# A change to a kernel

A Trainium2 kernel in raw Bass. Each change is traced through the code before it is run; then its result is given, and at the end why.

## The inputs

From the reference program:

~~~python
D_MODEL = 1024
BATCH = 1
SEQ = 256
DEPTH = 4
N_MIXERS = 4
HEAD_DIM = 64
RMS_EPS = 1e-6
NEG_INF = -1e30
TINY = 1e-30
Q_BLOCK = 128
A_HEADS = D_MODEL // HEAD_DIM
A_KV_HEADS = A_HEADS // 4
A_GROUP = A_HEADS // A_KV_HEADS
A_CMP_BLOCK = 32
A_CMP_STRIDE = 16
A_CMP_HIDDEN = 4 * HEAD_DIM
A_SEL_BLOCK = 64
A_SEL_TOPK = 16
A_WINDOW = 512
A_Q_BLOCK = 64
A_FORCE_BONUS = 1e3
A_SPLITS = (A_HEADS * HEAD_DIM,) + (A_KV_HEADS * HEAD_DIM,) * 6 + (3 * A_HEADS, D_MODEL)
A_IN = sum(A_SPLITS)
B_HEADS = D_MODEL // (2 * HEAD_DIM)
B_IN = 4 * D_MODEL
C_PATTERNS = ((128, 1), (512, 4), (2048, 16))
C_GROUPS = 3
C_HEADS = 4
C_V_DIM = D_MODEL // C_HEADS
C_Q_BLOCK = 64
C_IN = 2 * C_GROUPS * C_HEADS * HEAD_DIM + 2 * D_MODEL
D_HEADS = D_MODEL // HEAD_DIM
D_IN = 4 * D_MODEL
DEPTH_2 = 1
GRID_W = 64
NA_HEADS = 8
NA_HEAD_DIM = 64
NA_WIN_ROWS_MAX = 8
NA_WIN_COLS = 16
NA_WIDTH = NA_HEADS * NA_HEAD_DIM
MLA_HEADS = 8
MLA_Q_RANK = 256
MLA_KV_RANK = 128
MLA_NOPE_DIM = 64
def setup_inputs(seed=0):
    out = dict(first_inputs(seed))
    for name, value in second_inputs(seed + 1).items():
        if name != "x":
            out[name + "_2"] = value
    return out
def setup_inputs(seed=0):
    import zlib
    import numpy as np
    out = dict(_drawn_inputs(seed))
    spreads = {}
    factors = {'a_cmp_pos_k': 3.764,
     'b_lambda': 3.749,
     'b_sub_gain': 3.378,
     'b_ada_2': 4.562,
     'g_norm1_2': 8.0,
     'w_in_2': 3.036,
     'g_na_q_2': 8.0,
     'g_na_k_2': 8.0,
     'na_rpb_2': 8.0,
     'g_q_lat_2': 8.0,
     'w_uq_2': 8.0,
     'g_kv_lat_2': 8.0,
     'w_ukv_2': 4.933,
     'g_mla_q_2': 8.0,
     'g_mla_k_2': 8.0,
     'w_proj_na_2': 4.07,
     'w_proj_mla_2': 4.943,
     'w_out_2': 3.256,
     'g_norm2_2': 32.714,
     'e_bias_2': 12.843}
    for name, (base, spread) in spreads.items():
        noise = np.random.default_rng([zlib.crc32(name.encode()), seed]).standard_normal(out[name].shape)
        drawn = base * np.exp(spread * noise) if base else spread * noise
        out[name] = jnp.asarray(drawn.astype(out[name].dtype))
    for name, factor in factors.items():
        out[name] = (out[name] * factor).astype(out[name].dtype)
    return out
~~~

## The kernel

This version passes the check below. Parts that the changes do not touch are left out, as marked.

~~~python
import math
import numpy as np
import concourse.bass as bass
from concourse import mybir
from contextlib import ExitStack
S, D, P, T = 256, 1024, 128, 2
DC = D // P
HD = 64
RING = 3
SLOT = 4096
N_CMP, CMP_L, CMP_ST = 15, 32, 16
A_COLS = dict(q=0, kc=1024, vc=1280, ks=1536, vs=1792, kw=2048, vw=2304, gl=2560, z=2608)
# ... lines 13 to 21 left out
for _n, _w in (("pre", 4 * DC), ("g1", DC), ("g2", DC), ("c", DC), ("naq", 1), ("nak", 1), ("qlat", 2),
# ... lines 23 to 58 left out
    before = (p < q).astype(np.float32)
# ... lines 60 to 72 left out
def build(nc, A, out):
# ... lines 74 to 80 left out
    with ctx:
        def sb(name, *shape, dt=f32, stack=ctx):
            return stack.enter_context(nc.sbuf_tensor(name, [shape[0], int(np.prod(shape[1:]))], dt))
# ... lines 84 to 89 left out
        u_ = sb("u", P, T * D)
        V_ = sb("V", P, T * D)
        mod = sb("mod", P, 6 * D)
        w2_ = sb("w2", P, 4 * 64)
# ... lines 94 to 99 left out
        with ExitStack() as layers:
            uT_ = sb("uT", P, DC * S, stack=layers)
# ... lines 102 to 107 left out
            z_ = sb("z", P, T * D, stack=layers)
            gpost = sb("gpost", P, D, stack=layers)
        with ExitStack() as projections:
            uTl_ = sb("input_low", P, DC * S, dt=f32r, stack=projections)
            uTh_ = sb("input_high", P, DC * S, dt=f32r, stack=projections)
# ... lines 113 to 115 left out
        sb("over_uT", P, DC * S)
# ... lines 117 to 133 left out
        u = u_[:, :].rearrange("p (t n) -> p t n", t=T)
# ... lines 135 to 137 left out
        z = z_[:, :].rearrange("p (t n) -> p t n", t=T)
# ... lines 139 to 141 left out
        w2 = w2_[:, :].rearrange("p (v c n) -> p v c n", v=2, c=2)
        def small(a, n):
            return sm[:, a:a + n]
        ssq, lnv, rstd = small(0, 16), small(16, 16), small(32, 16)
# ... lines 146 to 172 left out
        o_done = sem("o_done")
        dch, ach, pch, pech = sem("dve_chain"), sem("act_chain"), sem("pool_chain"), sem("pe_chain")
        s_sq = sem("ready_for_rstd")
        s_rstd = sem("act_result")
        s_ms, s_hs, s_root = sem("mean_squares_ready"), sem("head_squares_ready"), sem("inverse_roots_ready")
        s_u = sem("u_ready")
        s_uT = sem("uT_ready")
        s_qkv = sem("qkv_ready")
# ... lines 181 to 243 left out
            def up(self, name, by=1):
                self.n[name] = self.n.get(name, 0) + by
                return self.n[name]
# ... lines 247 to 254 left out
            def link(self, ins):
                self.tick(ins)
                self.own()
# ... lines 258 to 273 left out
        UA, UB, UC, UN, UM = [], [], [], [], []
        for br in range(2):
            for hp in range(8):
                UA.append([head(QK[64 * i:64 * i + 64, hp, :], QK[64 * i:64 * i + 64, 8 + 4 * br + hp // 2, :],
                                16 + 16 * br + 2 * hp + i, (256 * br + 64 * (hp // 2), 64), 2 * hp + i) for i in range(2)])
        for hh in range(8):
            UB.append([head(QK[64 * i:64 * i + 64, hh, :], QK[64 * i:64 * i + 64, 8 + hh, :],
                            2 * hh + i, (128 * hh, 128), 2 * hh + i) for i in range(2)])
        for x in (0, 2, 4, 1, 3, 5):
            UC.append([head(QK[64 * i:64 * i + 64, x, :], QK[64 * i:64 * i + 64, 6 + x, :],
                            2 * x + i, (256 * ((2 * x + i) % 4), 256), 2 * x + i) for i in range(2)])
        for x in range(4):
            UN.append([head(QK[64 * i:64 * i + 64, x, :], QK[64 * i:64 * i + 64, 4 + x, :],
# ... lines 287 to 338 left out
        def cols(ap, a, n):
            return [(0, 8 * n, ap[:, a:a + n].rearrange("(c p) n -> p c n", p=P), n)]
        aw, bw, cw, dw, ew = A["a_w_in"][0], A["b_w_in"][0], A["c_w_in"][0], A["d_w_in"][0], A["w_in_2"][0]
        MOD = [cols(A["w_ada_2"][0], 512 * j, 512) for j in range(12)]
        LA = [cols(aw, c, n) for c, n in ((1024, 512), (0, 512), (512, 512), (2608, 512), (2560, 48), (3120, 512), (1536, 512), (2048, 512))]
        LA_CMP = [[(0, SLOT, A["a_cmp_w1_k"][0].rearrange("(c p) n -> p c n", p=P), 256)]]
        LB = [cols(bw, 512 * j, 512) for j in (6, 7, 4, 0, 1, 2, 3, 5)]
        LC = [cols(cw, 512 * j, 512) for j in (5, 6, 3, 0, 1, 2, 4)]
        LD = [cols(dw, 512 * j, 512) for j in (6, 7, 4, 0, 1, 2, 3, 5)]
        LE = [cols(ew, 1536, 416)] + [cols(ew, 512 * j, 512) for j in range(3)] + [cols(ew, 1952 + 512 * j, 512) for j in range(4)]
        LE_UP = [[(0, 1536, A["w_uq_2"][0].rearrange("(c p) n -> p c n", p=P), 768),
                  (1536, 1024, A["w_ukv_2"][0].rearrange("(c p) n -> p c n", p=P), 1024)]]
        LE_PROJ = [[(0, SLOT, A[n][0].rearrange("(c p) n -> p c n", p=P), 1024)] for n in ("w_proj_na_2", "w_proj_mla_2")]
        def outw(ap):
            return [cols(ap, 512 * j, 512) for j in range(2)]
# ... lines 354 to 364 stand in the diff
            return stream
        def closing(w_out):
            a, b = outw(w_out)
# ... lines 368 to 383 stand in the diff
        STREAM += [(None, 1, 0)]
# ... lines 385 to 393 stand in the diff
        SPLITS, at, fills, loaded = [], 0, 0, [0] * RING
        for loads, f, _ in STREAM:
            fills += f
            if loads is not None:
                loaded[at % RING] += 16 * len(loads)
                if any(loads is x for x in LA + LB + LC + LD + LE):
                    SPLITS.append((at % RING, loaded[at % RING], fills, loads[0][1]))
                at += 1
        FIRST = [sum(len(x) for x in (LA, LB, LC, LD)[:i]) for i in range(5)]
        GAINS = [lambda k, i=i: (pc("pre", i * DC + k), None) for i in range(4)] + [lambda k: (gs[:, k:k + 1], modc[:, k:k + 1])]
        block = ctx.enter_context(nc.Block())
        @block.sync
        def _(sp):
            sp.dma_start(h[:, :, :], A["x"][0].rearrange("(t p) n -> p t n", p=P)).then_inc(s_h, 16)
            n, fills, done_at, halves = 0, 0, [], 0
            for loads, f, ahead in STREAM:
                fills += f
                if loads is None:
# ... lines 412 to 415 left out
                if loads is LE[1]:
# ... lines 417 to 428 left out
                halves += ahead is HALF
                done_at.append((s_oa, halves) if ahead is HALF else (acc_done, fills + ahead))
# ... lines 431 to 474 left out
        def _(pe):
# ... lines 476 to 510 left out
            CH = [(128 * k, 128) for k in range(DC)]
            def tile_transposes(src, releaser="td"):
                for t in range(T):
                    pe.wait_ge(s_u, c.up("u"))
                    for k in range(0, DC, 4):
# ... lines 516 to 521 left out
            def mm_T(bank, w2_, col, n=256):
                for f in range(n // 128):
                    k = 0
                    for d in range(DC):
                        for y, x in PARTS:
                            last = nc.tensor.matmul(bank[:, 256 * f:256 * f + 256],
                                                    w2_[x][:, d, col + 128 * f:col + 128 * f + 128], in2[y][:, d, :],
                                                    start=(k == 0), stop=(k == 3 * DC - 1))
                            k += 1
                return last
            def mm_P(out_, w2_, t, col, n):
                k = 0
                for d in range(DC):
                    for x, y in PARTS:
                        last = nc.tensor.matmul(out_, in2[x][:, d, 128 * t:128 * t + 128], w2_[y][:, d, col:col + n],
                                                start=(k == 0), stop=(k == 3 * DC - 1))
                        k += 1
                return last
            def mm_R(out_, w, t, col, n, lhs=None, kc=DC):
                for d in range(kc):
                    last = nc.tensor.matmul(out_, uT[:, (lhs or 0) + d, 128 * t:128 * t + 128], w[:, d, col:col + n],
# ... lines 543 to 558 left out
                else:
                    mm_P(a[:, 0:n], w, 0, 0, n)
                    last = mm_P(b[:, 0:n], w, 1, 0, n)
                last.then_inc(acc_done, 1)
            def norm_in():
                for t in tile_transposes(u):
                    pass
                pe.wait_ge(s_uT, c.up("uT", 2))
            def one_tile(src, t):
                for k in range(0, DC, 4):
                    b = tr("td")
                    for j in range(4):
                        last = nc.tensor.transpose(b[:, 128 * j:128 * j + 128], src[:, t, 128 * (k + j):128 * (k + j) + 128], ident[:, :])
                    last.then_inc(tr_done, 1)
            def split_block(n):
                i = c.w % RING
# ... lines 575 to 583 stand in the diff
                        last = nc.tensor.matmul(out_, in2[x][:, d, 128 * t:128 * t + 128], w2_[y][:, d, 0:n],
                                                start=(k == 0), stop=(k == 3 * DC - 1))
                        k += 1
                return last
            def opening(n=512, n_=512):
                lows, w = split_block(n)
# ... lines 590 to 600 stand in the diff
            def modulation():
                w = slot()[:, :].rearrange("p (c n) -> p c n", n=512)
                a, _b = acc("d")
                for d in range(DC):
                    g = 32 * (d % 4)
                    last = nc.tensor.matmul(a[g:g + 32, :], last_bc(siluc[:, d:d + 1], 32)[:, 0, :], w[:, d, :],
                                            start=(d < 4), stop=(d >= 4))
                last.then_inc(acc_done, 1)
            def scores(un, nk0, releaser="d"):
                a, b = acc(releaser)
                for x, bk in ((un[0], a), (un[1], b)):
                    nc.tensor.matmul(bk[:, 0:256], x["q"][:, 128:256], x["k"][:, 0:256], start=True, stop=True)
                    last = nc.tensor.matmul(bk[:, 256:256 + nk0], x["q"][:, 0:128], x["k"][:, 0:nk0],
                                            start=True, stop=True)
                last.then_inc(acc_done, 1)
            def head_values(blocks, x, buf, dv, ready):
# ... lines 617 to 625 left out
            def attention(units, blocks, dv, last_block, more_at, mods_after=()):
                nk0 = 128 if blocks is CAUSAL else 256
                probs = probs_causal if blocks is CAUSAL else probs_full
                pe.wait_ge(s_qkv, c.up("qkv"))
                ready = {}
                def unit_scores(un):
                    scores(un, nk0, "a" if un[0]["b"] is None else "d")
                def probs_T(n):
                    pe.wait_ge(s_p, c.up("p"))
                    for i in range(2):
                        at = c.tr % 2
                        b = tr("ta" if on_act(n, i) else "td")
                        for k, (qt, kb) in enumerate(blocks):
                            last = nc.tensor.transpose(b[:, 128 * k:128 * k + 128],
                                                       probs[:, n % 2, qt, i, 128 * kb:128 * kb + 128], ident[:, :])
                        last.then_inc(tr_done, 1)
                        ready[n, i] = prev["tr", at]
# ... lines 643 to 654 stand in the diff
                    probs_T(n)
                    if n >= 1:
                        values(n - 1, units[n - 1])
                values(len(units) - 1, units[-1])
            def joint_attention(mods_after):
                pe.wait_ge(s_qkv, c.up("qkv"))
                ready = {}
                def probs_T(h):
                    pe.wait_ge(s_add, h + 1)
                    c.up("p")
                    at = c.tr % 2
                    b = tr("ta")
                    for k, (qt, kb) in enumerate(CAUSAL):
                        x = (0 if qt else 256) + 128 * kb
                        last = nc.tensor.transpose(b[:, 128 * k:128 * k + 128], Pj[h // 2][0][:, h % 2, x:x + 128], ident[:, :])
                    last.then_inc(tr_done, 1)
                    ready[h] = prev["tr", at]
                scores(UC[0], 128)
                proj("RR")
                pe.wait_ge(s_qkv, c.up("qkv"))
                for n in range(6):
                    if n + 1 < 6:
                        scores(UC[n + 1], 128)
                    if n in mods_after:
                        modulation()
                pe.wait_ge(s_qkv, c.up("qkv"))
# ... lines 681 to 685 left out
            def project_out(src):
                w = [slot()[:, :].rearrange("p (c n) -> p c n", n=512) for _ in range(2)]
                for t in range(T):
                    pe.wait_ge(s_u, c.up("u"))
                    one_tile(src, t)
                for t in range(T):
# ... lines 692 to 698 left out
                    for d in range(DC):
                        if d == DC // 2:
                            pe.wait_ge(s_u, c.up("u"))
                            one_tile(u, 0)
                        last = nc.tensor.matmul(b[:, :], uT[:, d, 128 * t:128 * t + 128], w[1][:, d, :],
                                                start=(d == 0), stop=(d == DC - 1))
                    last.then_inc(acc_done, 1)
            def columns():
                a, _b = acc("d")
                for k, base in enumerate((0, D, 3 * D, 4 * D)):
                    for d in range(DC):
# ... lines 710 to 777 left out
            attention(UA, CAUSAL, 64, "TR", (8,), MODS_A)
# ... lines 779 to 782 left out
            attention(UB, CAUSAL, 128, "RR", (1, 4), MODS_B)
# ... lines 784 to 787 left out
            joint_attention(MODS_C)
# ... lines 789 to 793 left out
            pe.wait_ge(s_qkv, c.up("qkv", 3))
# ... lines 795 to 847 left out
            pe.wait_ge(s_u, c.up("u"))
# ... lines 849 to 871 left out
            pe.wait_ge(s_u, c.up("u"))
# ... lines 873 to 877 left out
            attention(UN + UM, FULL, 64, "RR", (4,))
# ... lines 879 to 901 left out
            pe.wait_ge(s_u, c.up("u"))
            one_tile(u, 1)
# ... lines 904 to 909 left out
            def shared_gate_up(t, chunks):
                for d in chunks:
                    last = nc.tensor.matmul(banks[t][:, :], uT[:, d, 128 * t:128 * t + 128], shg[:, d, :],
                                            start=(d == 0), stop=(d == DC - 1))
                if d == DC - 1:
# ... lines 915 to 923 left out
            def gate_up(j, b, chunks):
                for d in chunks:
                    for i in range(2):
                        last = nc.tensor.matmul(hid_bank[CAP * i:CAP * i + CAP, :], xg[:, d, 128 * j + CAP * i:128 * j + CAP * i + CAP],
                                                guv[b][i][:, d, :], start=(d == 0), stop=(d == DC - 1))
                if d == DC // 2 - 1:
                    last.then_inc(gu_free[0], 1)
                if d == DC - 1:
# ... lines 932 to 956 left out
            shared_gate_up(0, range(DC))
# ... lines 958 to 968 left out
            shared_gate_up(1, range(DC // 2))
# ... lines 970 to 975 left out
            shared_gate_up(1, range(DC // 2, DC))
# ... lines 977 to 1004 left out
            def step(g, j, b, loads, iteration, first=False):
# ... lines 1006 to 1010 left out
                gate_up(j, b, range(2, DC // 2))
                pe.wait_ge(gu_in[b][1], loads * 32)
                gate_up(j, b, range(DC // 2, DC))
# ... lines 1014 to 1044 left out
        def _(act):
# ... lines 1046 to 1056 left out
            def funcs(kind, *args):
                act.wait_ge(s_sq, c.up("sq"))
                kind(*args)
            def do_exp(dst, src, scale):
                nc.scalar.activation(dst, src, ACT.Exp, scale=scale).then_inc(s_rstd, 1)
            def do_sigmoid(dst, src, scale=1.0):
# ... lines 1063 to 1066 left out
            def opening_square(t, scratch=QK_):
                act.wait_ge(s_sq, c.up("sq"))
# ... lines 1069 to 1073 left out
            def input_high(layer, t):
                for k in range(0, DC, 4):
# ... lines 1076 to 1078 left out
                    for j in range(4):
                        x, y = in2[0][:, k + j, 128 * t:128 * t + 128], b[:, 128 * j:128 * j + 128]
                        gain, shift = GAINS[layer](k + j)
                        last = nc.scalar.activation(x, y, ACT.Copy, scale=gain) if shift is None else \
# ... lines 1083 to 1104 left out
            def z_silu(n):
                w_high(3)
                funcs(do_sigmoid, u[:, :, :], z[:, :, :])
# ... lines 1108 to 1112 left out
            def attention(units, blocks, load=None, at=0, after=None):
                nb = 128 * len(blocks)
                probs = probs_causal if blocks is CAUSAL else probs_full
                def exps(n, un):
                    act.wait_ge(s_mx, c.up("mx"))
                    job = un[0]["job"]
                    pair = (acc_M + n - len(UN)) % 2
                    for qt in (1, 0):
                        nk = 256 if (qt or blocks is FULL) else 128
                        for i in range(2):
                            x = probs[:, n % 2, qt, i, 0:nk]
                            y = x if un[0]["b"] is not None else banks[2 * pair + i][:, 256 - 256 * qt:512 - 256 * qt]
                            last = nc.scalar.activation(x, y, ACT.Exp, bias=nm[:, qt, job + i:job + i + 1],
                                                        scale=-1.0 if blocks is CAUSAL else 1.0, accum_out=rs[:, qt, job + i:job + i + 1])
                    last.then_inc(s_p, 1)
                    c.up("p")
                    if un[0]["b"] is None:
                        act.wait_ge(s_p, c.n["p"])
                        act.sem_inc(free["a", pair], 1)
# ... lines 1132 to 1139 left out
                exps(0, units[0])
                for n in range(len(units)):
                    if load is not None and n == at:
                        load()
                    evac(n)
                    if n + 1 < len(units):
                        exps(n + 1, units[n + 1])
                    if after is not None:
                        after(n)
# ... lines 1149 to 1174 left out
            def conditioning():
                funcs(do_sigmoid, siluc[:, 0:8], siluc[:, 8:16])
                act.wait_ge(s_sq, c.up("sq"))
                me.link(nc.scalar.activation(sinr, sinr, ACT.Sin))
                nc.scalar.activation(cosr, cosr, ACT.Sin).then_inc(s_rstd, 1)
            for t in range(T):
                opening_square(t)
            act.wait_ge(s_const, 32)
            input_high(0, 0)
            w_high()
            input_high(0, 1)
            late_consts()
            gp(0)
            w_high(4)
            funcs(do_sigmoid, gelu_t[0:124, :], gelu_t[0:124, :], 1.5957691216057308)
            w_high(2)
# ... lines 1191 to 1199 stand in the diff
                act.wait_ge(s_mz, 1)
                act.dma_start(mod[0:1, :], A["b_ada_2"]).then_inc(s_row, 16)
            attention(UA, CAUSAL, load_mod, 3)
            next_layer(0)
            z_silu(len(LB))
            gp(1)
            funcs(do_exp, lamc[:, 0:2], lamc[:, 0:2], 1.0)
            o_before = c.o
            def squares_behind(n):
                if n >= 2:
                    sub_squares([n - 2], o_before)
            attention(UB, CAUSAL, after=squares_behind)
            sub_squares([6, 7], o_before)
            act.wait_ge(s_sub, 16)
            next_layer(1)
            z_silu(len(LC))
# ... lines 1216 to 1237 left out
            funcs(do_sigmoid, z[:, :, :], z[:, :, :])
            funcs(do_sigmoid, u[:, :, 0:512], u[:, :, 0:512])
            c.tr += 14
            attention(UN + UM, FULL)
            funcs(do_sigmoid, u[:, :, 512:1024], u[:, :, 512:1024])
# ... lines 1243 to 1248 left out
            act.wait_ge(s_sq, c.up("sq"))
# ... lines 1250 to 1291 left out
        def _(pool):
# ... lines 1293 to 1303 left out
            def tile_roots(tiles=range(T)):
                for t in tiles:
# ... lines 1306 to 1308 left out
                    nc.gpsimd.tensor_tensor(rstd[:, x], lnv[:, x], powc, ALU.pow).then_inc(s_root, 1)
            def head_roots(*parts):
# ... lines 1311 to 1315 left out
                nc.gpsimd.tensor_tensor(rstd[:, a:a + n], lnv[:, a:a + n], last_bc(powc[:, 0], n), ALU.pow).then_inc(s_root, 1)
# ... lines 1317 to 1325 left out
            for first, n, seen in ((0, 6, 12), (8, 6, 12), (6, 2, 14), (14, 2, 16)):
                pool.wait_ge(s_sub, seen)
                me.link(nc.gpsimd.tensor_scalar(lnv[:, first:first + n], ssq[:, first:first + n], 1.0 / 128, EPS, ALU.mult, ALU.add))
                nc.gpsimd.tensor_tensor(rstd[:, first:first + n], lnv[:, first:first + n], last_bc(powc[:, 0], n), ALU.pow)\
# ... lines 1330 to 1353 left out
        def _(dve):
# ... lines 1355 to 1366 left out
            def act_does():
                dve.wait_ge(s_rstd, c.up("rstd"))
            def roots():
                dve.wait_ge(s_root, c.up("root"))
            def tr_in(dst, n, gains):
                for k in range(0, n, 2):
                    dve.wait_ge(tr_done, c.tr + 1)
                    b = banks[4 + c.tr % 2]
                    for j in range(min(2, n - k)):
                        w, s1, s2, op = gains(k + j)
                        last = v.tensor_scalar(dst[0:w, k + j, :], b[0:w, 256 * j:256 * j + 256], s1, s2, ALU.mult, op) \
                            if s2 is not None else v.tensor_scalar(dst[0:w, k + j, :], b[0:w, 256 * j:256 * j + 256], s1, None, ALU.mult)
# ... lines 1379 to 1384 left out
            def uT_ready():
                tr_own()
                dve.sem_inc(s_uT, 1)
            def tile_in(dst, t, gains=None, ready=uT_ready):
                for k in range(0, DC, 4):
                    dve.wait_ge(tr_done, c.tr + 1)
                    b = banks[4 + c.tr % 2]
                    if gains is None:
                        last = v.tensor_copy(dst[:, k:k + 4, 128 * t:128 * t + 128], b.rearrange("p (j s) -> p j s", j=4))
                    else:
                        for j in range(4):
                            _w, s1, s2, op = gains(k + j)
                            x, y = dst[:, k + j, 128 * t:128 * t + 128], b[:, 128 * j:128 * j + 128]
                            last = v.tensor_scalar(x, y, s1, s2, ALU.mult, op) if s2 is not None else \
# ... lines 1399 to 1413 left out
            def next_low():
                if c.n["split"] not in FIRST[1:] + [len(SPLITS)]:
                    w_low()
            def plain(k):
                return P, 1.0, None, None
            def norm_out(t):
                roots()
                v.tensor_scalar(u[:, t, :], h[:, t, :], rstd[:, t:t + 1], None, ALU.mult).then_inc(s_u, 1)
            def input_low(layer, t):
                for k in range(0, DC, 4):
# ... lines 1424 to 1426 left out
                    for j in range(4):
                        gain, shift = GAINS[layer](k + j)
                        if shift is None:
# ... lines 1430 to 1436 left out
                    if shift is not None:
# ... lines 1438 to 1440 left out
                if shift is None:
# ... lines 1442 to 1444 left out
                dve.sem_inc(s_uT, 1)
            def evac(dst0, dst1, n=512, scale=None):
                a, b, f = acc_in()
                for dst, x in ((dst0, a), (dst1, b)):
                    last = v.tensor_copy(dst, x[:, 0:n]) if scale is None else \
                        v.tensor_scalar(dst, x[:, 0:n], scale, None, ALU.mult)
                last.then_inc(f, 1)
                next_low()
            def flat(ap):
                return ap.rearrange("p a b -> p (a b)")
            def silu_z():
                own_acc()
                dve.sem_inc(s_sq, 1)
            def silu_end():
                act_does()
                link(v.tensor_tensor(z_[:, :], z_[:, :], u_[:, :], ALU.mult))
# ... lines 1461 to 1477 left out
            def attention(units, blocks, put, over, last_block, mods_after=()):
                nb = 128 * len(blocks)
                probs = probs_causal if blocks is CAUSAL else probs_full
                def soft(n, un):
                    if c.tr > 0:
                        dve.wait_ge(tr_done, c.tr)
                    job, bi = un[0]["job"], un[0]["b"]
                    if bi is None:
                        c.acc += 1
                        dve.wait_ge(acc_done, c.acc)
                        pair = acc_pair().rearrange("p (i k) -> p i k", i=2)
                        v.tensor_reduce(nm[:, 1, job:job + 2], pair[:, :, 0:256], AX.X, ALU.max, negate=True)
                        v.tensor_reduce(nm[:, 0, job:job + 2], pair[:, :, 256:512], AX.X, ALU.max, negate=True).then_inc(s_mx, 1)
                        return
                    a, b, f = acc_in()
                    if blocks is CAUSAL:
                        scores_max(acc_pair(), lambda qt, i: probs[:, n % 2, qt, i, 0:256 if qt else 128], bi, job).then_inc(f, 1)
                        own_acc()
                        dve.sem_inc(s_mx, 1)
                        return
                    pair = acc_pair().rearrange("p (i k) -> p i k", i=2)
                    d1, d0 = probs[:, n % 2, 1, :, :], probs[:, n % 2, 0, :, :]
                    for x, y, qt in ((d1, pair[:, :, 0:256], 1), (d0, pair[:, :, 256:512], 0)):
                        for i in range(2):
                            r3 = na_bias[qt][:, bi + i, :].rearrange("p (r c) -> p r c", c=64)
                            rev = bass.AP(r3.tensor, r3.offset + 63, [r3.ap[0], [64, 4], [-1, 64]])
                            last = v.tensor_tensor(x[:, i, :].rearrange("p (r c) -> p r c", c=64),
                                                   y[:, i, :].rearrange("p (r c) -> p r c", c=64), rev, ALU.add)
                    last.then_inc(f, 1)
                    own_acc()
                    v.tensor_reduce(nm[:, 1, job:job + 2], d1, AX.X, ALU.max, negate=True)
                    v.tensor_reduce(nm[:, 0, job:job + 2], d0, AX.X, ALU.max, negate=True).then_inc(s_mx, 1)
                def probs_T(n):
                    if not on_act(n, 1):
                        dve.wait_ge(tr_done, c.tr + 2)
                        i = (c.tr + 1) % 2
                        v.tensor_copy(probsT[:, 2 * (n % 2) + 1, 0:nb], banks[4 + i][:, 0:nb]).then_inc(free["td", i], 1)
                        c.up(("td", i))
                    c.tr += 2
                def coefficients(un):
                    job = un[0]["job"]
                    dve.wait_ge(s_p, c.up("p"))
                    x = cf[:, :, job:job + 2]
                    link(v.reciprocal(x, rs[:, :, job:job + 2]))
                    if over is not None:
                        tick(v.tensor_tensor(x, x, over(job), ALU.mult))
                def values(un):
                    own()
# ... lines 1526 to 1534 stand in the diff
                    probs_T(n)
                    if n >= 1:
                        coefficients(units[n - 1])
                        values(units[n - 1])
                coefficients(units[-1])
                if blocks is CAUSAL:
                    dve.sem_inc(s_attn, 1)
                values(units[-1])
                own_o()
            def joint_attention(mods_after):
                def soft(n):
                    a, b, f = acc_in()
                    hp, g = n // 3, n % 3
                    scores_max(acc_pair(), lambda qt, i: Pj[hp][g][:, i, 0:256] if qt else Pj[hp][g][:, i, 256:384],
                               UC[n][0]["b"], UC[n][0]["job"]).then_inc(f, 1)
                    if g == 2:
                        own_acc()
                        v.tensor_reduce(top[:, :, 2 * hp:2 * hp + 2], nm_j[:, :, 2 * hp:2 * hp + 2, :], AX.X, ALU.min).then_inc(s_mx, 1)
                soft(0)
                last_values()
                for n in range(6):
                    if n + 1 < 6:
                        soft(n + 1)
                    if n in mods_after:
                        mods(1)
                dve.sem_inc(s_attn, 1)
# ... lines 1561 to 1580 left out
            def mods(n):
# ... lines 1582 to 1587 left out
            def project_out(i, combine=None):
                for t in range(T):
                    if combine is not None:
                        combine(t)
                    dve.sem_inc(s_u, 1)
# ... lines 1593 to 1596 left out
                for t in range(T):
# ... lines 1598 to 1600 left out
                    v.scalar_tensor_tensor(u[:, t, :], psum[:, 1024 * pair:1024 * pair + 1024], rstd[:, t:t + 1],
                                           gpost[:, :], ALU.mult, ALU.mult).then_inc(f, 1)
                    own_acc()
                    v.tensor_tensor(h[:, t, :], h[:, t, :], u[:, t, :], ALU.add).then_inc(s_sq, 1)
# ... lines 1605 to 1610 left out
            def head_sums(x, nh, width, tmp=QK_):
# ... lines 1612 to 1616 left out
                dve.sem_inc(s_hs, 1)
            def head_scale(x, nh, width):
                roots()
                for t in range(T):
                    xt = x[:, t, 0:nh * width].rearrange("p (a b) -> p a b", a=nh)
                    tick(v.tensor_tensor(xt, xt, last_bc(rstd[:, nh * t:nh * t + nh], width), ALU.mult))
# ... lines 1623 to 1629 left out
            for _ in range(T):
                dve.sem_inc(s_sq, 1)
            def conditioning():
                cpar = par[:, PC["c"][0]:PC["c"][1]]
                dve.wait_ge(s_cc, 16)
                v.tensor_copy(siluc[:, 8:16], cpar).then_inc(s_sq, 1)
                act_does()
                link(v.tensor_tensor(siluc[:, 0:8], siluc[:, 0:8], cpar, ALU.mult))
                dve.sem_inc(s_u, 1)
# ... lines 1639 to 1650 left out
                for dst, shift in ((sinr, 0.0), (cosr, 0.25)):
                    link(v.tensor_scalar(turn, ang, 1.0 / two_pi, shift, ALU.mult, ALU.add))
                    link(v.tensor_scalar(turn, turn, magic, None, ALU.add))
                    link(v.tensor_scalar(turn, turn, magic, None, ALU.subtract))
                    link(v.scalar_tensor_tensor(dst, turn, -c1, ang, ALU.mult, ALU.add))
                    link(v.scalar_tensor_tensor(dst, turn, -c2, dst, ALU.mult, ALU.add))
                    link(v.scalar_tensor_tensor(dst, turn, -c3, dst, ALU.mult, ALU.add))
                    if shift:
                        link(v.tensor_scalar(dst, dst, math.pi / 2, None, ALU.add))
                    link(v.tensor_scalar(dst, dst, 3.1415925, -3.1415925, ALU.min, ALU.max))
                dve.sem_inc(s_sq, 1)
                act_does()
            for t in range(T):
                norm_out(t)
            input_low(0, 0)
# ... lines 1666 to 1672 stand in the diff
                    for r2 in range(2):
# ... lines 1674 to 1680 stand in the diff
                for r in range(2):
                    v.tensor_copy(Xc[0:64, vi, r:r + 3:2, :], y[64 * r:64 * r + 64, :, :])
                    last = v.tensor_copy(Xc[64:128, vi, r:r + 3:2, 0:255], y[64 * r:64 * r + 64, :, 1:256])
            last.then_inc(f, 1)
            own_acc()
            next_low()
            for vi, n in enumerate(("posk", "posv")):
                x = Xc[:, vi, :, :]
                shifted = bass.AP(x.tensor, x.offset, [x.ap[0], [2, 16], [256, 4], [16, 15]])
                p_ = par[:, PC[n][0]:PC[n][0] + 16]
                at = bass.AP(p_.tensor, p_.offset, [p_.ap[0], [1, 16], [0, 4], [0, 15]])
                last = v.tensor_tensor(Xp[:, vi, :, :].rearrange("p l (g n) -> p l g n", g=4), shifted, at, ALU.add)
            last.then_inc(s_xp, 1)
            for j in range(2):
                evac(flat(QK[:, 4 * j:4 * j + 2, :]), flat(QK[:, 4 * j + 2:4 * j + 4, :]), scale=0.125)
# ... lines 1696 to 1703 left out
            v.tensor_tensor(gt, gt, gx, ALU.mult).then_inc(s_sq, 1)
# ... lines 1705 to 1710 left out
                .then_inc(free["td", k], 1)
            c.up(("td", k))
            c.tr += 1
            evac(gate[:, 0, 0:48], gate[:, 1, 0:48], n=48)
            own_acc()
            dve.sem_inc(s_sq, 1)
            a, b, f = acc_in()
            dve.wait_ge(s_id, 3)
            for r in range(2):
                v.tensor_copy(kcT[64 * r:64 * r + 64, 0:60], a[0:64, 0:60])
            for r in range(4):
                last = v.tensor_copy(vd[32 * r:32 * r + 15, :, 64 * r:64 * r + 64], b[0:15, 0:256].rearrange("p (g n) -> p g n", g=4))
            last.then_inc(f, 1)
            own_acc()
            dve.sem_inc(s_hid, 1)
# ... lines 1726 to 1731 stand in the diff
            for t in range(T):
                for r, bk in ((0, a), (1, b)):
                    last = v.tensor_tensor(pc_[:, t, r:16:2, 0:15],
                                           bk[:, 128 * t:128 * t + 128].rearrange("p (h n) -> p h n", n=16)[:, :, 0:15],
                                           cbias[:, t, r:16:2, :], ALU.add)
            last.then_inc(f, 1)
            own_acc()
            for t in range(T):
                link(v.tensor_reduce(ssq, pc_[:, t, :, 0:15], AX.X, ALU.max))
                v.tensor_tensor(pc_[:, t, :, 0:15], pc_[:, t, :, 0:15], last_bc(ssq, 15), ALU.subtract).then_inc(s_sq, 1)
                act_does()
                link(v.tensor_tensor(pc_[:, t, :, 0:15], pc_[:, t, :, 0:15], mid_bc(cmask[:, t, :], 16), ALU.mult))
                link(v.tensor_reduce(ssq, pc_[:, t, :, 0:15], AX.X, ALU.add))
                link(v.tensor_scalar(ssq, ssq, 1e-30, None, ALU.max))
# ... lines 1746 to 1762 stand in the diff
                                       bank.rearrange("p (t j d) -> p t j d", t=2, j=4), last_bc(gate[:, :, 4 * g:4 * g + 4], 64), ALU.mult)
            def put_A(x, bank):
                hh = x["job"] % 16
                if x["job"] < 32:
                    dve.wait_ge(*written[hh // 4])
                else:
                    dve.wait_ge(free["o", hh % 2], c.n["o", hh % 2] - 8)
                for t in range(T):
                    y = u[:, t, 64 * hh:64 * hh + 64]
                    last = v.scalar_tensor_tensor(y, bank[:, 64 * t:64 * t + 64], cf[:, t, x["job"]:x["job"] + 1], y, ALU.mult, ALU.add)
# ... lines 1773 to 1778 stand in the diff
                own_acc()
                dve.sem_inc(s_qkv, 1)
            attention(UA, CAUSAL, put_A, lambda job: gate[:, :, job:job + 2], second_branch, MODS_A)
            def combine_A(t):
                link(v.tensor_tensor(u[:, t, :], u[:, t, :], z[:, t, :], ALU.mult))
            project_out(0, combine_A)
            def qkv(blocks, nq, early, after_silu=None):
                for j in range(2):
                    evac(z[:, 0, 512 * j:512 * j + 512], z[:, 1, 512 * j:512 * j + 512])
                silu_z()
                evac(V[:, 0, 0:512], V[:, 1, 0:512])
                for j in range(blocks):
                    a, b, f = acc_in()
                    for x, t0 in ((a, 4 * j), (b, 4 * j + 2)):
                        for y in range(2):
# ... lines 1794 to 1796 left out
                    if j in (early, blocks - 1):
                        own_acc()
                        dve.sem_inc(s_qkv, 1)
                    next_low()
                    if j == 0:
                        silu_end()
                        if after_silu is not None:
                            after_silu()
            def last_values():
                evac(V[:, 0, 512:1024], V[:, 1, 512:1024])
                own_acc()
                dve.sem_inc(s_qkv, 1)
            lam_init = 0.8 - 0.6 * math.exp(-0.3 * 1)
            def lambdas():
                dve.wait_ge(s_lam, 32)
                link(v.scalar_tensor_tensor(z_[:, :].rearrange("p (a d) -> p a d", d=128), z_[:, :].rearrange("p (a d) -> p a d", d=128),
# ... lines 1813 to 1816 left out
                dve.sem_inc(s_sq, 1)
            qkv(4, 8, 2, lambdas)
# ... lines 1819 to 1833 left out
            attention(UB, CAUSAL, put_B, lambda job: mid_bc(lamc[:, 4:6], 2), last_values_B, MODS_B)
            roots()
            roots()
            def combine_B(t):
                for heads in (range(6), range(6, 8)):
                    if heads[0] == 6:
                        roots()
                    for hh in heads:
                        y, k = slice(128 * hh, 128 * hh + 128), 8 * t + hh
                        tick(v.scalar_tensor_tensor(u[:, t, y], u[:, t, y], rstd[:, k:k + 1], z[:, t, y], ALU.mult, ALU.mult))
                own()
            project_out(1, combine_B)
            qkv(3, 6, 1)
            dve.wait_ge(s_bias, 3)
            joint_attention(MODS_C)
            project_out(2)
            qkv(4, 8, 2)
# ... lines 1851 to 1881 left out
            dve.sem_inc(s_attn, 1)
# ... lines 1883 to 1907 left out
            dve.sem_inc(s_hs, 1)
            evac(NQ[:, 0, :], NQ[:, 1, :])
            roots()
            for a, n, at in ((0, 256, 0), (256, 128, 2)):
                for t in range(T):
                    tick(v.tensor_scalar(LAT[:, t, a:a + n], LAT[:, t, a:a + n], rstd[:, at + t:at + t + 1], None, ALU.mult))
            own()
            dve.sem_inc(s_u, 1)
# ... lines 1916 to 1951 left out
            dve.sem_inc(s_sq, 1)
            head_scale(MK, 8, 96)
            dve.sem_inc(s_u, 1)
# ... lines 1955 to 1957 left out
            dve.sem_inc(s_qkv, 1)
            evac(u[:, 0, 0:512], u[:, 1, 0:512])
            own_acc()
            dve.sem_inc(s_sq, 1)
# ... lines 1962 to 1964 left out
            dve.sem_inc(s_qkv, 1)
            def second_gate():
                evac(u[:, 0, 512:1024], u[:, 1, 512:1024])
                own_acc()
                dve.sem_inc(s_sq, 1)
# ... lines 1970 to 1974 left out
            attention(UN + UM, FULL, put_E, None, second_gate)
            dve.sem_inc(s_attn, 1)
            for t in range(T):
                dve.sem_inc(s_u, 1)
# ... lines 1979 to 1986 left out
            for t in range(T):
# ... lines 1988 to 1991 left out
                v.tensor_tensor(MG[:, t, :], MG[:, t, :], MG2[:, t, :], ALU.add).then_inc(s_u, 1)
            for t in range(T):
                tile_in(uT, t)
            for t in range(T):
# ... lines 1996 to 1999 left out
                v.tensor_tensor(h[:, t, :], h[:, t, :], u[:, t, :], ALU.add).then_inc(s_sq, 1)
                norm_out(t)
                tile_in(uT, t, lambda k: (P, gs[:, 8 + k:9 + k], modc[:, 16 + k:17 + k], ALU.add))
            dve.sem_inc(s_sq, 1)
# ... lines 2004 to 2041 left out
            dve.sem_inc(s_r1, 1)
# ... lines 2043 to 2056 left out
            dve.sem_inc(s_r2, 1)
# ... lines 2058 to 2073 left out
            dve.sem_inc(s_r2, 1)
# ... lines 2075 to 2078 left out
            dve.sem_inc(s_ty, 1)
# ... lines 2080 to 2148 left out
def kernel(**inputs):
# ... lines 2150 to 2158 left out
    put("pre", cols(f["norm_pre"].reshape(-1), 4 * DC))
    put("g1", cols(f["g_norm1_2"], DC))
    put("g2", cols(f["g_norm2_2"], DC))
    put("c", cols(f["c_2"], DC))
# ... lines 2163 to 2173 left out
    for n in ("sh", "exp"):
        given[n + "_gate_up"] = by_partition(np.concatenate([f[f"w_{n}_gate_2"][0], f[f"w_{n}_up_2"][0]], axis=-1))
        given[n + "_down"] = by_partition(f[f"w_{n}_down_2"][0])
# ... lines 2177 to 2188 left out
~~~

## The check

Each version is built for the chip and then run in the instruction-level simulator with its race detector on. The run must end, and the outputs must be finite and agree with the reference within bounds. A version can fail by a data race, a semaphore race, a deadlock, NaN or inf, wrong values, a read of memory that it has not written, or a refusal by the build. The simulator fills memory that was never written with NaN and refuses most reads of bytes that still belong to an earlier tile. The race detector takes semaphore waits and drains, with what follows from them, as order. Queue order serves between TensorE's matmuls and transposes, except in the row-tile case below; on another engine it does not order a compute instruction's write after an earlier compute instruction's read, whatever the distance. It also counts as data races, when nothing orders them, two engines on one PSUM bank and 32-partition quadrant, reads included; two matmuls from different row tiles of one tiling mode into one bank and quadrant; and two Pool instructions in which different Q7 cores both read or both write the same 16 partitions, the cores being counted from each operand's start partition. A wait on an engine's compute instruction covers its earlier compute instructions. Most reads of SBUF or PSUM bytes last written under another tensor's name are refused, padding included.

## Change 1, to the kernel above

~~~diff
--- before.py
+++ after.py
@@ -354,11 +354,11 @@
         def one(loads, fills=1):
             return [(w, fills, 0) for w in loads]
         HALF = None
-        def with_mods(units, after, mods):
+        def with_mods(units, after, mods, early=2):
             blocks = iter(MOD[mods:mods + len(after)])
             stream = []
             for n in range(units):
-                if n + 1 < units:
+                if early <= n + 1 < units:
                     stream.append((None, 1, 0))
                 if n in after:
                     stream.append((next(blocks), 1, 0))
@@ -368,16 +368,16 @@
             return [(a, 0, HALF), (b, 2, 0)]
         def fills_of(stream):
             return sum(f for _, f, _ in stream)
-        FIRST_SCORES = [(None, 1, 0)]
+        FIRST_SCORES, FIRST_TWO = [(None, 1, 0)], [(None, 2, 0)]
         MODS_A, MODS_B, MODS_C = (4, 6, 8, 10, 12, 14), (0, 2, 4, 6), (2, 4)
         STREAM = one(LA[0:3]) + one(LA_CMP) + one(LA[3:5]) + [(None, 1, 0)]
-        STREAM += one(LA[5:6]) + [(None, 1, 0)] + one(LA[6:7]) + FIRST_SCORES + one(LA[7:]) + with_mods(len(UA), MODS_A, 0)
+        STREAM += one(LA[5:6]) + [(None, 1, 0)] + one(LA[6:7]) + FIRST_TWO + one(LA[7:]) + with_mods(len(UA), MODS_A, 0)
         acc_out = [fills_of(STREAM)]
         STREAM += closing(A["a_w_out"][0])
-        STREAM += one(LB[:-1]) + FIRST_SCORES + one(LB[-1:]) + with_mods(len(UB), MODS_B, 6)
+        STREAM += one(LB[:-1]) + FIRST_TWO + one(LB[-1:]) + with_mods(len(UB), MODS_B, 6)
         acc_out.append(fills_of(STREAM))
         STREAM += closing(A["b_w_out"][0])
-        STREAM += one(LC[:-1]) + FIRST_SCORES + one(LC[-1:]) + with_mods(len(UC), MODS_C, 10)
+        STREAM += one(LC[:-1]) + FIRST_SCORES + one(LC[-1:]) + with_mods(len(UC), MODS_C, 10, 1)
         acc_out.append(fills_of(STREAM))
         STREAM += closing(A["c_w_out"][0])
         STREAM += one(LD)
@@ -385,9 +385,9 @@
         acc_before_D = fills_of(STREAM)
         acc_out.append(fills_of(STREAM))
         STREAM += closing(A["d_w_out"][0])
-        STREAM += one(LE[0:4]) + [(None, 2, 0)] + one(LE_UP, 4) + one(LE[4:7]) + FIRST_SCORES + one(LE[7:])
-        acc_M = fills_of(STREAM) + len(UN) - 1
-        STREAM += [(None, 7, 0)] + one(LE_PROJ, 2)
+        STREAM += one(LE[0:4]) + [(None, 2, 0)] + one(LE_UP, 4) + one(LE[4:7]) + FIRST_TWO + one(LE[7:])
+        acc_M = fills_of(STREAM) + len(UN) - 2
+        STREAM += [(None, 6, 0)] + one(LE_PROJ, 2)
         a_, b_ = outw(A["w_out_2"][0])
         STREAM += [(a_, 0, HALF), (b_, 2, 0)]
         acc_router = fills_of(STREAM)
@@ -575,9 +575,11 @@
                 slot()
                 m = c.up("split")
                 return 2 * m, [x[:, 0:8 * n].rearrange("p (c n) -> p c n", n=n) for x in (w_hi[(m - 1) % 2], w_lo[i])]
-            def half_P(out_, w2_, t, n, lows=None):
+            def half_P(out_, w2_, t, n, lows=None, midway=None):
                 k = 0
                 for d in range(DC):
+                    if midway is not None and d == DC // 2:
+                        midway()
                     if lows is not None and d % 4 == 0:
                         pe.wait_ge(s_wl, lows - (d == 0))
                     for x, y in PARTS:
@@ -590,11 +592,12 @@
                 pe.wait_ge(s_uT, c.up("uT"))
                 a0, b0 = acc("d")
                 half_P(a0[:, 0:n], w, 0, n, lows)
-                pe.wait_ge(s_u, c.up("u"))
-                one_tile(u, 1)
+                def second_tile():
+                    pe.wait_ge(s_u, c.up("u"))
+                    one_tile(u, 1)
                 lows, w_ = split_block(n_)
                 a1, b1 = acc("d")
-                half_P(a1[:, 0:n_], w_, 0, n_, lows)
+                half_P(a1[:, 0:n_], w_, 0, n_, lows, second_tile)
                 pe.wait_ge(s_uT, c.up("uT"))
                 half_P(b0[:, 0:n], w, 1, n).then_inc(acc_done, 1)
                 half_P(b1[:, 0:n_], w_, 1, n_).then_inc(acc_done, 1)
@@ -643,12 +646,15 @@
                 def values(n, un):
                     for i, x in enumerate(un):
                         head_values(blocks, x, 2 * (n % 2) + i, dv, ready[n, i])
-                unit_scores(units[0])
+                for n in range(2):
+                    if n in more_at:
+                        pe.wait_ge(s_qkv, c.up("qkv"))
+                    unit_scores(units[n])
                 proj(last_block)
                 for n in range(len(units)):
-                    if n + 1 in more_at:
+                    if n >= 1 and n + 1 in more_at:
                         pe.wait_ge(s_qkv, c.up("qkv"))
-                    if n + 1 < len(units):
+                    if 2 <= n + 1 < len(units):
                         unit_scores(units[n + 1])
                     if n in mods_after:
                         modulation()
@@ -1191,9 +1197,9 @@
             funcs(do_sigmoid, gate[:, :, 0:48], gate[:, :, 0:48])
             conditioning()
             w_high()
+            funcs(do_sigmoid, u[:, :, :], z[:, :, :])
             for qt in range(2):
                 funcs(do_exp, pc_[:, qt, :, 0:15], pc_[:, qt, :, 0:15], 1.0)
-            funcs(do_sigmoid, u[:, :, :], z[:, :, :])
             c.tr += 3
             c.o += 4
             def load_mod():
@@ -1526,9 +1532,10 @@
                     for x in un:
                         o_in(put, x)
                 soft(0, units[0])
+                soft(1, units[1])
                 last_block()
                 for n in range(len(units)):
-                    if n + 1 < len(units):
+                    if 2 <= n + 1 < len(units):
                         soft(n + 1, units[n + 1])
                     if n in mods_after:
                         mods(1)
@@ -1666,7 +1673,7 @@
             w_low()
             input_low(0, 1)
             w_low()
-            def keys_values(br):
+            def keys_values(br, low=True):
                 a, b, f = acc_in()
                 y = a[:, :].rearrange("p (f s) -> p f s", f=2)
                 for r in range(2):
@@ -1674,7 +1681,8 @@
                         g0 = 8 + 4 * br + r
                         v.tensor_copy(QK[64 * r2:64 * r2 + 64, g0:g0 + 3:2, :], y[64 * r:64 * r + 64, :, :])
                 v.tensor_copy(V[:, :, 256 * br:256 * br + 256], b[:, :].rearrange("p (t n) -> p t n", t=2)).then_inc(f, 1)
-                next_low()
+                if low:
+                    next_low()
             a, b, f = acc_in()
             for vi, bk in ((0, a), (1, b)):
                 y = bk[:, :].rearrange("p (f s) -> p f s", f=2)
@@ -1726,6 +1734,8 @@
             act_does()
             conditioning()
             evac(z[:, 0, 512:1024], z[:, 1, 512:1024])
+            silu_z()
+            c.up("rstd")
             a, b, f = acc_in()
             cbias = cc("cbias").rearrange("p (t h n) -> p t h n", t=2, n=15)
             cmask = cc("cmask").rearrange("p (t n) -> p t n", t=2)
@@ -1746,17 +1756,16 @@
                 link(v.reciprocal(ssq, ssq))
                 link(v.tensor_tensor(pc_[:, t, :, 0:15], pc_[:, t, :, 0:15], last_bc(ssq, 15), ALU.mult))
             dve.sem_inc(s_hid, 1)
-            dve.sem_inc(s_sq, 1)
+            link(v.tensor_tensor(z_[:, :], z_[:, :], u_[:, :], ALU.mult))
             for k in range(2):
                 dve.wait_ge(tr_done, c.tr + 1)
                 i = c.tr % 2
                 v.tensor_copy(flat(pcT[:, 4 * k:4 * k + 4, :]), banks[4 + i][:, :]).then_inc(free["td", i], 1)
                 c.up(("td", i))
                 c.tr += 1
-            keys_values(0)
+            keys_values(0, low=False)
             own_acc()
             dve.sem_inc(s_qkv, 1)
-            silu_end()
             written = {}
             def put_compressed(g, bank):
                 return v.tensor_tensor(u[:, :, 256 * g:256 * g + 256].rearrange("p t (j d) -> p t j d", j=4),
@@ -1773,6 +1782,8 @@
                 return last
             for g in range(4):
                 written[g] = o_in(put_compressed, g)
+                if g == 1:
+                    next_low()
             dve.wait_ge(s_bias, 1)
             def second_branch():
                 keys_values(1)
~~~

### Trace

1. The diff in order.
   - `with_mods` gains `early=2`, so one `(None, 1, 0)` fewer is produced by default.
   - `FIRST_TWO = [(None, 2, 0)]` replaces `FIRST_SCORES` in A, B and E. C passes `early=1`.
   - `acc_M` uses `len(UN) - 2`, and 7 becomes 6.
   - `half_P` gains `midway`, run at `d == DC // 2`.
   - `opening` moves `pe.wait_ge(s_u, ...)` and `one_tile(u, 1)` into that callback, inside the half_P for `a1`. This touches banks 4 and 5, `tr_done`, `s_u` and `s_wl`.
   - PE `attention` issues two score pairs before `proj`.
   - ACT moves the layer A sigmoid ahead of the two exps.
   - DVE `attention` calls `soft(1, ...)` before `last_block()`.
   - `keys_values` gains `low`.
   - DVE calls `silu_z()` and `c.up("rstd")` before the compressed scores, and multiplies z by u after them.
   - `next_low()` moves to g == 1.

2. Stream counts. For A, `len(UA)` is 16. Before: 1 from FIRST_SCORES, then 15 from `n + 1 < units`. After: 2, then `2 <= n + 1 < 16`, which is 14. Both total 16. B has 8 units: 1 + 7 against 2 + 6. C keeps `1 <= n + 1 < 6`, which is 5, plus 1. E: 1 + 7 against 2 + 6. `acc_M` gains 1 from the extra fill and loses 1 from the subtraction, so it is unchanged, and the fill parity in `exps` uses the same base. However, the fill of LE[7] now comes after two scores. With `acc_M` counted through LE[7], unit n >= 2 still sits at the same ordinal. These counts agree.

3. Sigmoid move in layer A. ACT order is now gate sigmoid, conditioning, `w_high()`, the sigmoid into u, exp, exp. DVE increments `s_sq` for the gate, twice in conditioning, once in `silu_z()`, then once per t. The order matches. `c.up("rstd")` accounts for the sigmoid's completion without a wait. The next `act_does()` waits for the first exp, one count later, and ACT's earlier sigmoid is covered by it. The multiply `z_ * u_` follows both exps, and `link` orders it before later DVE use. The old final `sem_inc(s_sq, 1)` went with the old sigmoid. This closes.

4. The `opening` callback. Does anything needed before d == 4 depend on the transposes that now sit at d == 4? In `half_P`:
   `if midway is not None and d == DC // 2: midway()`
   `if lows is not None and d % 4 == 0: pe.wait_ge(s_wl, lows - (d == 0))`
   DC is 8, so `midway` runs at d = 4. At d = 0 the wait on `s_wl` comes first. `split_block` gives `m = c.up("split")` and returns `2 * m`. The first block has m = 1 and waits for 1, then 2. The second has m = 2 and waits for `s_wl` >= 3 at d = 0, then 4 at d = 4.

5. Who brings `s_wl` to 3? The lines of `w_low` are left out, but its count is fixed by the PE side: two increments per block, one for each half of the weight's low part. If one `w_low()` is one block, the first gives 2 and the second supplies 3 and 4. `next_low` tests `c.n["split"]` against FIRST, whose entries count blocks, and calls `w_low()` once per consumed block. That makes one call one block. The DVE program at the start is:
   `norm_out(t)` for both t, `input_low(0, 0)`, `w_low()`, `input_low(0, 1)`, `w_low()`.
   The second `w_low()` therefore stands after `input_low(0, 1)`.

6. What does `input_low(0, 1)` need? It forms tile 1 of the low input from transposed u in the transpose banks. Its wait line is left out, but `tile_in`, which consumes the same kind of banks, has `dve.wait_ge(tr_done, c.tr + 1)`. Without such a wait, or one that follows from it on another engine, the passing version would race with PE. Tile 1's transposes come only from `one_tile(u, 1)`, which ends each group with `last.then_inc(tr_done, 1)`. In the new code that stands inside `second_tile`, at d = 4 of the second block's half_P.

7. Does another path make block 2's parts earlier? The ACT program is `input_high(0, 0)`, `w_high()`, `input_high(0, 1)`, `late_consts()`, `gp(0)`, `w_high(4)`. The layer A calls are `w_high()`, `w_high(4)`, `w_high(2)` and `w_high()`. LA has 8 blocks, and 1 + 4 + 2 + 1 = 8, so the default is one block. Block 2's high part is hence also behind `input_high(0, 1)`, which reads tile 1's transposes. The low part is what the high part leaves over, so it could not precede it either. No helper supplies the third increment.

8. The first trip by hand. PE transposes tile 0, waits for `s_uT`, and runs `half_P(a0, ...)` with waits of 1 and 2, which the first `w_low()` meets. `split_block(n_)` takes block 2, and `acc("d")` takes the second free pair. At d = 0 PE waits for `s_wl` >= 3, with the value at 2. DVE is in `input_low(0, 1)`, waiting for a tile 1 transpose. ACT is in `input_high(0, 1)`, waiting for the same. PE's queue cannot reach `one_tile(u, 1)` past its own wait. In the earlier order `one_tile(u, 1)` stood before this half_P, so both waits were fed. The cycle is PE on DVE on PE, and no DMA or Pool instruction increments either semaphore in the printed lines.

9. The remaining places, briefly. PE `attention` issues `scores` for units 0 and 1, then `proj`. DVE does `soft(0)`, `soft(1)`, `last_block()`, in the same order. For B, `more_at` holds 1: the added `if n in more_at` waits for `s_qkv` once more at n = 1, and the loop's `n >= 1` guard avoids a second count. B's first two counts come from `qkv(4, 8, 2)` at j = 2 and 3, before `soft(0)`, so they do not depend on `last_block()`. For A and E, `more_at` is 8 and 4, so it is untouched there. The moved `next_low()` still precedes `second_branch`, which PE reaches only later. None of these is met before step 8.

10. Weighing. The cycle in step 8 holds on every schedule, since it rests on program order in three queues, and it falls in layer A's opening before any attention code. The body of `w_low` and the call of `opening` for layer A are not printed, but the `lows` arithmetic and the `w_high` counts leave little room. The Trainium skill's hang page ("Debugging Trainium Hangs") names an unsatisfiable set of semaphore waits as a usual cause of a kernel-level hang, and that is the shape here. The run is expected to stop with PE, DVE and ACT waiting.

Verdict before the run: it deadlocks (chance of passing: 5 in 100).

### Result

The version passed the check.

## Why change 1 passed

A near version failed with a data race:

~~~text
RaceCondition: Single-core race (core 0)
WRITE(u) without proper synchronization with prior op WRITE(u) which is Activation instruction #50, but this WRITE is only synchronized with Activation instructions through #49.
Prior Instruction I-5661 : ACT Activation wait:S[ready_for_rstd]>=9 out=[dt.float32@u_set:[[2048, 128], [1, 2048]]] in=[dt.float32@z_set:[[2048, 128], [1, 2048]], 0, 1, 0] func=ActivationFunctionType.Sigmoid  update:S[act_result]++1
[cut]
~~~

From that version to this one:

~~~diff
--- before.py
+++ after.py
@@ -1198,7 +1198,7 @@
             conditioning()
             w_high()
+            funcs(do_sigmoid, u[:, :, :], z[:, :, :])
             for qt in range(2):
                 funcs(do_exp, pc_[:, qt, :, 0:15], pc_[:, qt, :, 0:15], 1.0)
-            funcs(do_sigmoid, u[:, :, :], z[:, :, :])
             c.tr += 3
             c.o += 4
@@ -1735,4 +1735,6 @@
             conditioning()
             evac(z[:, 0, 512:1024], z[:, 1, 512:1024])
+            silu_z()
+            c.up("rstd")
             a, b, f = acc_in()
             cbias = cc("cbias").rearrange("p (t h n) -> p t h n", t=2, n=15)
@@ -1755,5 +1757,5 @@
                 link(v.tensor_tensor(pc_[:, t, :, 0:15], pc_[:, t, :, 0:15], last_bc(ssq, 15), ALU.mult))
             dve.sem_inc(s_hid, 1)
-            dve.sem_inc(s_sq, 1)
+            link(v.tensor_tensor(z_[:, :], z_[:, :], u_[:, :], ALU.mult))
             for k in range(2):
                 dve.wait_ge(tr_done, c.tr + 1)
@@ -1783,5 +1785,4 @@
                 if g == 1:
                     next_low()
-            silu_end()
             dve.wait_ge(s_bias, 1)
             def second_branch():
~~~

The easiest place to break was layer A's use of `u`. ACT writes the sigmoid of z into all of `u`, and `put_compressed` then writes its results into `u` from DVE. In the near version the sigmoid came after both exps, and `silu_end()`, with its wait, stood after the `put_compressed` loop. Its message shows the sigmoid as Activation instruction #50, waiting for `ready_for_rstd` >= 9, while DVE's write was ordered only through #49. The DVE writer is not named; it is likely the first `put_compressed`. The 9 fits the printed order: 2 opening squares, gelu, gate, 2 in conditioning, 2 exps, then the sigmoid.

This version issues the sigmoid before the exps. `silu_z()` releases it, and `c.up("rstd")` counts its increment, so each later `act_does()` waits for an exp behind it. By the check's rule, a wait on an engine's compute instruction covers its earlier compute instructions. The linked multiply `z_[:, :], z_[:, :], u_[:, :]` then reads `u` before `put_compressed` overwrites it.

The moved `one_tile(u, 1)` concerns only calls of `opening`. Layer A's first weight blocks are evacuated in transposed form, so they do not come from `opening`. The simulator pass settles nothing about the chip.

The trace in hindsight. Step 4 went wrong by placing `opening` in layer A, and steps 5 to 8 and 10 built the cycle on that. DVE's `w_low()`, `input_low(0, 1)`, `w_low()` is layer A's order, but `opening` calls only `half_P`, whose outputs have tokens on the partitions. Layer A's first accumulator is read as `y = bk[:, :].rearrange("p (f s) -> p f s", f=2)` into `Xc`, and the next block goes into `QK`: both are transposed, the form of `mm_T`. `opening` fits `qkv`, which starts with two evacuations into z. `norm_in` transposes both tiles without any weight wait between them, and is likely what layer A calls; that call is not printed. With it, `s_wl` >= 3 does not stand before layer A's tile 1 transposes. The claim of a cycle "on every schedule" had no basis, and the pass refutes it. In the layers that do call `opening`, the low parts that it waits for before `second_tile` must be made without tile 1's transposes. The DVE lines that do so are not printed; that they exist is inferred from the pass.

Step 3 gave the correct covering wait, but never named the later writer of `u`, `put_compressed`, which the near run shows to be the exposed access.

To carry over. When a wait or transpose moves inside a helper, match each caller's output layout to the consumer's evacuation before pairing it with another engine's sequence. When a completion is counted but not waited for, check that a later wait on that engine precedes every reuse of its buffer.
